# A change to a kernel

A Trainium2 kernel in raw Bass. Each change is traced through the code before it is run; then its result is given, and at the end why.

## The inputs

From the reference program:

~~~python
D_MODEL = 1024
BATCH = 1
SEQ = 256
DEPTH = 2
HEAD_DIM = 64
N_HEADS = D_MODEL // HEAD_DIM
SB_HEADS = N_HEADS // 4
DIL_HEADS = N_HEADS - SB_HEADS
DIL_PATTERNS = ((128, 1), (512, 4), (2048, 16))
DIL_GROUP_HEADS = DIL_HEADS // len(DIL_PATTERNS)
OUT_WIDTH = (SB_HEADS + DIL_GROUP_HEADS) * HEAD_DIM
BLOCK = 128
N_BUCKETS = 32
MAX_DISTANCE = 2048
D_FF = 2816
RWKV_HEAD = 64
RWKV_HEADS = D_MODEL // RWKV_HEAD
D_DECAY_LORA = 64
D_AAA_LORA = 64
D_GATE_LORA = 160
NORM_EPS = 1e-6
GN_EPS = 64e-5
NEG_INF = -1e30
N_EVEN = (DEPTH + 1) // 2
N_ODD = DEPTH // 2
D_PLE = 256
D_POOL = 512
D_CONV = D_MODEL - D_POOL
POOL_WINDOWS = (2, 4, 8, 16)
N_POOL_GROUPS = len(POOL_WINDOWS)
POOL_GROUP_DIM = D_POOL // N_POOL_GROUPS
CONV_WIDTH = 31
D_IN_PROJ = D_POOL + 2 * D_CONV
D_FF_DENSE = 2816
N_EXPERTS = 8
TOP_K = 2
D_FF_EXPERT = 3584
N_DENSE = (DEPTH + 1) // 2
N_MOE = DEPTH // 2
DEEPNORM_ALPHA = (2.0 * DEPTH) ** 0.25
DEEPNORM_BETA = (8.0 * DEPTH) ** -0.25
def setup_inputs(seed=0):
    out = dict(first_inputs(seed))
    for name, value in second_inputs(seed + 1).items():
        if name != "x":
            out[name + "_2"] = value
    return out
def setup_inputs(seed=0):
    import zlib
    import numpy as np
    out = dict(_drawn_inputs(seed))
    spreads = {}
    factors = {'attn_q_norm': 7.901,
     'attn_k_norm': 7.716,
     'rw_w1': 8.0,
     'rw_w2': 8.0,
     'rw_a2': 2.903,
     'rw_kk': 80.579,
     'rw_lnx_b': 8.0,
     'pool_scale_2': 23.347,
     'conv_b_2': 6.582,
     'conv_ln_g_2': 27.573,
     'conv_ln_b_2': 29.994}
    for name, (base, spread) in spreads.items():
        noise = np.random.default_rng([zlib.crc32(name.encode()), seed]).standard_normal(out[name].shape)
        drawn = base * np.exp(spread * noise) if base else spread * noise
        out[name] = __import__('jax').numpy.asarray(drawn.astype(out[name].dtype))
    for name, factor in factors.items():
        out[name] = (out[name] * factor).astype(out[name].dtype)
    return out
~~~

## The kernel

This version passes the check below. Parts that the changes do not touch are left out, as marked.

~~~python
from contextlib import ExitStack
import numpy as np
import concourse.bass as bass
from concourse import mybir
F32 = mybir.dt.float32
F32R = mybir.dt.float32r
ALU = mybir.AluOpType
ACT = mybir.ActivationFunctionType
AX_X = mybir.AxisListType.X
P = 128
D = 1024
T = 256
KT = D // P
TT = T // P
# ... lines 15 to 18 left out
UNIT = KT * CHUNK
HEAD = 64
# ... lines 21 to 33 left out
POOL_WINDOWS = (2, 4, 8, 16)
# ... lines 35 to 38 left out
RAW_SLOTS = 3
MORE_SLOTS = 2
MORE_RAW_AT = 9 * KT * T
AFTER_MIXES = {("rw_wo", 3): ("rw_wv", 3, 4), ("ffn_w_gate", 33): ("rw_wk", 3, 7), ("ffn_w_up", 33): ("rw_wr", 3, 8)}
# ... lines 43 to 68 left out
def constant_arrays():
    row, col = np.arange(P)[:, None], np.arange(P)[None, :]
    c = np.zeros((P, N_CONST), np.float32)
    def put(name, value):
        at = CONST_AT[name]
# ... lines 74 to 85 left out
    before = (row < col).astype(np.float32)
    stick = np.concatenate([before, np.ones((P, P), np.float32), before], axis=1)
    dil = []
    for tile in range(TT):
        keys = np.arange(P * (tile + 1))[None, :]
# ... lines 91 to 102 left out
    count = np.stack([1.0 / np.minimum(t + 1.0, w) for w in POOL_WINDOWS]).astype(np.float32)
    count = np.broadcast_to(count.reshape(1, -1), (P, 4 * T))
# ... lines 105 to 116 left out
    def several(name, first, n, split=True):
# ... lines 118 to 156 left out
class Track:
    def __init__(self, semaphore):
        self.semaphore, self.value, self.count, self.counted = semaphore, {}, 0, False
    def step(self, name):
        self.count += 1
        if self.counted:
            assert self.value[name] == self.count, (name, self.value[name], self.count)
        else:
            assert name not in self.value, name
            self.value[name] = self.count
        return self.semaphore, 1
    def at(self, name):
        return self.semaphore, self.value[name] if self.counted else 1
    def recount(self):
        self.count, self.counted = 0, True
class Uncounted:
# ... lines 173 to 175 left out
    scalar_tensor_tensor = tensor_copy = tensor_reduce = reciprocal = memset = wait_ge = then_inc = silent
# ... lines 177 to 183 left out
class Kernel:
    def __init__(self, nc, ctx, dram, out):
# ... lines 186 to 208 left out
        at = nc.sbuf_base
        self.xn = sb("normed_T", KT * T)
        other_hi = nc.alloc_sbuf_tensor_at("other_source_hi", [P, KT * T], F32R, offset=at)
        at = nc.sbuf_base
# ... lines 213 to 215 left out
        self.arena = sb("arena", ARENA)
# ... lines 217 to 221 left out
        self.std, self.rstd, self.mean = sb("std", T), sb("rstd", T), sb("mean", T)
        self.crowded = sb("crowded", 1, mybir.dt.int32)
        self.bank = [ctx.enter_context(nc.psum_tensor(f"bank{i}", [P, 512], F32)) for i in range(8)]
        more = [self.arena[:, MORE_RAW_AT + i * UNIT:MORE_RAW_AT + (i + 1) * UNIT] for i in range(MORE_SLOTS)]
# ... lines 226 to 243 left out
        self.rw_mm, self.rw_act, self.rw_dve = track("rwkv_lora_done"), track("rwkv_evicted"), track("rwkv_mixed")
# ... lines 245 to 249 left out
        self.pair_fin = [track(f"pair{i}_finished") for i in range(PAIRS)]
# ... lines 251 to 271 left out
    def place_units(self):
        first = min(n for n, (name, _, _) in enumerate(self.stream) if name.startswith("exp_"))
        self.first_wide = first
        turn = [RAW_SLOTS + i for i in range(MORE_SLOTS)] + [(first - len(AFTER_MIXES) + i) % RAW_SLOTS for i in range(RAW_SLOTS)]
        self.slot, self.landing, self.before = [], [], []
        held = [[] for _ in self.raw_slots]
        placed = 0
        for n, (name, i, _) in enumerate(self.stream):
# ... lines 280 to 297 left out
    def col(self, name, i=0):
        return self.param[:, PARAM_AT[name] + i:PARAM_AT[name] + i + 1]
    def con(self, name):
        at = CONST_AT[name]
        return self.const[:, at:at + dict(CONSTS)[name]]
# ... lines 303 to 307 left out
        at = slice((j % HALVES) * HALF, (j % HALVES + 1) * HALF)
# ... lines 309 to 319 left out
        before = [j for j, (m, _) in enumerate(k.halves) if m < n]
# ... lines 321 to 345 left out
def mm(k, dst, lhsT, rhs, start, stop, shared=False):
    return k.pe.matmul(dst, lhsT, rhs, start=start, stop=stop, skip_group_check=shared)
def mm3(k, dst, w, at, src, src_at, start, stop, shared, moving_weights=False):
    for i, (a, b) in enumerate(((0, 0), (0, 1), (1, 0))):
        lhsT, rhs = (src[b][:, src_at], w[a][:, at]) if moving_weights else (w[a][:, at], src[b][:, src_at])
        ins = mm(k, dst, lhsT, rhs, start and i == 0, stop and i == 2, shared)
# ... lines 352 to 369 left out
        ins = mm(k, k.bank[bank][:, 0:T], k.con("ones"), blk(k.sq, i), i == 0, i == n_k - 1)
    ins.then_inc(*k.norm_sums.step((f, "square")))
def root_scalar(k, f, bank, n, eps):
    k.act.wait_ge(*k.norm_sums.at((f, "square")))
    k.act.activation(k.std[:, :], k.bank[bank][:, 0:T], ACT.Sqrt, bias=k.con(eps),
                     scale=1.0 / n).then_inc(*k.norm_roots.step((f, "std")))
def root_vector(k, f):
    k.dve.wait_ge(*k.norm_roots.at((f, "std")))
    k.dve.reciprocal(k.rstd[:, :], k.std[:, :]).then_inc(*k.normed.step((f, "rstd")))
    k.dve.wait_ge(*k.normed.at((f, "rstd")))
# ... lines 380 to 387 left out
        ins = mm(k, k.bank[bank][:, 0:T], k.con("ones"), blk(z, i), i == 0, i == n_k - 1)
# ... lines 389 to 406 left out
def norm_to_x_scalar(k, f, z, gain, bias, layer):
    layer_norm_scalar(k, f, z, 4, KT)
    for i in range(KT):
        k.act.wait_ge(*k.normed.at((f, "scaled", i)))
        k.act.activation(blk(k.x, i), blk(z, i), ACT.Identity, bias=k.col(bias, layer * KT + i),
                         scale=1.0).then_inc(*k.x_normed.step((f, i)))
# ... lines 413 to 417 left out
def source_from_norm_scalar(k, fill, f, z, bias, layer, high):
    for i in range(KT):
        k.act.wait_ge(*k.normed.at((f, "scaled", i)))
        k.act.activation(high(i), blk(z, i), ACT.Identity, bias=k.col(bias, layer * KT + i),
                         scale=1.0).then_inc(*k.src_hi.step((fill, i)))
    for i in range(KT):
        k.act.activation(blk(k.x, i), blk(z, i), ACT.Identity, bias=k.col(bias, layer * KT + i),
                         scale=1.0).then_inc(*k.x_normed.step((f, i)))
# ... lines 426 to 449 left out
def ffn_tensor(k, f, tr, names, first, n, late=False):
    gate_name, up_name, down_name = names
    for i in range(n):
        banks = unit_banks(k, i)
        for part, name in ((0, gate_name), (1, up_name)):
            for s in range(2):
                j = k.half[name, first + i, s]
                k.pe.wait_ge(k.w_ready, j + 1)
                for b in range(2):
                    if s == 0 and i >= 2:
                        k.pe.wait_ge(*tr.hidden.at((f, i - 1, b, ("gate_sum", "bank")[part])))
                    if part == 1 and s == 0 and i == 1 and b == 1 and late:
                        k.pe.wait_ge(*k.norm_roots.at((f, "std")))
# ... lines 463 to 471 left out
        if late and i == 0:
            k.pe.wait_ge(k.consts_landed, 16)
            k.pe.wait_ge(*k.square_sum.at((f, 1)))
            mm(k, k.bank[7][:, 0:T], k.con("ones"), blk(k.sq, 0), True, True).then_inc(*k.norm_sums.step((f, "square")))
# ... lines 476 to 492 left out
def ffn_scalar(k, f, tr, names, first, n, late=False):
    gate_name, up_name, down_name = names
    def silus(i):
        for b in range(2):
            piece = blk(k.act_buf, 2 * (i % 2) + b)
            k.act.wait_ge(*tr.hidden.at((f, i, b, "gate" if late else "gate_sum")))
            k.act.activation(piece, piece, ACT.Silu).then_inc(*tr.gates.step((f, i, b, "silu")))
    def low(i, b, tile, part):
        bank = unit_banks(k, i)[b][part]
        k.act.copy(blk(tile, 2 * (i % 2) + b), bank[:, T:2 * T]).then_inc(*tr.gates.step((f, i, b, ("gate", "up")[part])))
# ... lines 503 to 527 left out
def ffn_vector(k, f, tr, names, first, n, late=False):
    gate_name, up_name, down_name = names
    def rooted(i, b, tile, before, name):
        j = 2 * (i % 2) + b
        k.dve.wait_ge(*tr.hidden.at((f, i, b, before)))
        k.dve.tensor_tensor(blk(tile, j), blk(tile, j), k.rstd[:, :], ALU.mult).then_inc(*tr.hidden.step((f, i, b, name)))
    def total(i, b, tile, part, name):
        piece = blk(tile, 2 * (i % 2) + b)
        k.dve.wait_ge(*tr.gates.at((f, i, b, ("gate", "up")[part])))
# ... lines 537 to 591 left out
def half_ffn_scalar(k, which, before):
    f = f"half{which}"
    for i in range(KT):
# ... lines 595 to 603 left out
        k.act.activation(blk(k.source[0], i), blk(k.x, i), ACT.Copy,
                         scale=k.col("ffn_norm", which * KT + i)).then_inc(*k.src_hi.step((f, i)))
# ... lines 606 to 633 left out
def project_tensor(k, name, i, bank, fill=None, tokens_first=False, between=None):
# ... lines 635 to 664 left out
        self.Q, self.K, self.V = k.arena[:, 0:A], k.arena[:, A:2 * A], k.arena[:, 2 * A:3 * A]
        at = 3 * A
        self.bias = k.arena[:, at:at + GROUP_HEADS * N_GROUPS * N_LOGIT]
# ... lines 668 to 676 left out
        self.slot = [self.work[:, 8 * T + i * cols:8 * T + (i + 1) * cols] for i in range(4)]
# ... lines 678 to 698 left out
def attention_tensor(k):
    a = AttentionTiles(k)
    for i in range(12):
# ... lines 702 to 714 left out
        for u in NORM_AFTER.get(i, ()):
            if u >= 5:
                k.pe.wait_ge(*k.at_act.at(("root", u - 2)))
# ... lines 718 to 747 left out
    at = slice((MERGED_AT + 2 * u + s) * T, (MERGED_AT + 2 * u + s + 1) * T)
    for c in blocks:
        ins = mm3(k, k.bank[OUT_BANKS[c // 2]][:, (c % 2) * T:(c % 2 + 1) * T], k.weights(j), slice(c * P, (c + 1) * P),
                  k.source, at, u == 0 and s == 0 and c % 2 == 0, u == 1 and s == 1, True)
# ... lines 752 to 756 left out
    bank = k.bank[SUMS_BANK]
# ... lines 758 to 760 left out
        ins = mm(k, bank[:, T + tt:T + tt + 1], k.sq[:, tt * P:(tt + 1) * P], k.con("ones")[:, 0:1], True, True)
    ins.then_inc(*k.norm_sums.step(("attn", "square")))
def stick_scores_tensor(k, a, h):
    rows, block, bank = slice(HEAD * (h % 2), HEAD * (h % 2) + HEAD), h // 2, k.bank[h]
# ... lines 765 to 771 left out
    bank, plus, between = k.bank[h], a.slot[h][:, N_LOGIT:2 * N_LOGIT], a.slot[h][:, 2 * N_LOGIT:3 * N_LOGIT]
# ... lines 773 to 779 left out
    rows, bank, wt = slice(HEAD * (h % 2), HEAD * (h % 2) + HEAD), k.bank[h], a.slot[h][:, 3 * N_LOGIT:4 * N_LOGIT]
# ... lines 781 to 826 left out
def attention_scalar(k):
# ... lines 828 to 833 left out
    k.act.mul(a.minus, k.con("ident"), -1.0).then_inc(*k.at_act.step("minus"))
    for i in range(12):
        split_hi(k, "attn_w_in", i, 0)
        if i == 3:
            for h in range(SB_HEADS):
                soft = a.slot[h][:, 0:N_LOGIT]
                k.act.wait_ge(*k.at_act.at(("exp", h)))
                k.act.activation(soft, soft, ACT.Ln, bias=k.con("one"), scale=1.0).then_inc(*k.at_act.step(("ln", h)))
# ... lines 842 to 848 left out
        bank = k.bank[unit_bank(i)]
# ... lines 850 to 864 left out
        if i == 2:
# ... lines 866 to 869 left out
            for h in range(SB_HEADS):
                soft = a.slot[h][:, 0:N_LOGIT]
                k.act.wait_ge(*k.at_act.at(("abs", h)))
                k.act.activation(soft, soft, ACT.Exp, scale=-1.0).then_inc(*k.at_act.step(("exp", h)))
# ... lines 874 to 878 left out
        for u in NORM_AFTER.get(i, ()):
            if u >= 5:
                k.act.wait_ge(*k.at_dve.at(("root", u - 2)))
            k.act.wait_ge(*k.at_mm.at(("head_sum", u)))
            k.act.activation(a.norm_tiles(u)[0], k.bank[6 + u % 2][:, :], ACT.Sqrt, scale=1.0 / HEAD)\
                .then_inc(*k.at_act.step(("root", u)))
# ... lines 885 to 923 left out
def attention_vector(k):
# ... lines 925 to 930 left out
    for i in range(12):
# ... lines 932 to 949 left out
        if i == 11:
            k.dve.wait_ge(*k.at_pool.at("bias"))
            dilated_logits_vector(k, a, 0)
        split_lo(k, "attn_w_in", i, 1)
        if i == 1:
            root_vector(k, "attn")
            k.dve.wait_ge(*k.norm_roots.at(("attn", "std_of_token")))
            k.dve.reciprocal(a.rstd_of_token, a.std_of_token).then_inc(*k.normed.step(("attn", "rstd_of_token")))
# ... lines 958 to 964 left out
        for u in NORM_AFTER.get(i, ()):
            s_s, s_r = a.norm_tiles(u)
            unit = a.unit(u)
            k.dve.wait_ge(*k.at_act.at(("root", u)))
            k.dve.reciprocal(s_r, s_s).then_inc(*k.at_dve.step(("root", u)))
            k.dve.wait_ge(*k.at_dve.at(("root", u)))
# ... lines 971 to 1010 left out
def dilated_share_vector(k, a, j):
    for tt in (1, 0):
# ... lines 1013 to 1015 left out
        k.dve.reciprocal(small[:, 3:4], small[:, 2:3]).then_inc(*k.at_dve.step(("inverse", j, tt)))
        k.dve.wait_ge(*k.at_dve.at(("inverse", j, tt)))
        k.dve.tensor_scalar(w4[:, 0:width], w4[:, 0:width], small[:, 3:4], None, ALU.mult)\
            .then_inc(*k.at_dve.step(("share", j, tt)))
def attention_gpsimd(k):
# ... lines 1021 to 1028 left out
        ins = k.pool.tensor_tensor(piece, piece, masked, ALU.add)
    ins.then_inc(*k.at_pool.step("bias"))
    squares_gpsimd(k, "attn")
    k.pool.wait_ge(*k.normed.at(("attn", "least_square")))
    for u in range(3, 9):
        square = head_square(k, u).rearrange("p (b t) -> p b t", b=2)
        least = a.least_square.rearrange("p (o t) -> p o t", o=1).to_broadcast([P, 2, T])
        k.pool.wait_ge(*k.at_act.at(("unit", u)))
        k.pool.tensor_tensor(square, square, least, ALU.add).then_inc(*k.at_pool.step(("squares", u)))
class RwkvTiles:
    def __init__(self, k):
        A = KT * T
        self.ld, self.r, self.kx, self.a = (k.arena[:, i * A:(i + 1) * A] for i in range(4))
        self.g = k.arena[:, 5 * A:6 * A]
        self.xx = self.bonus = k.arena[:, 6 * A:7 * A]
        self.VN = k.arena[:, 10 * A:11 * A]
        self.xm = {MIX_W: self.VN, MIX_A: self.g, MIX_K: k.arena[:, 7 * A:8 * A], MIX_G: self.VN,
                   MIX_R: k.arena[:, 8 * A:9 * A], MIX_V: k.arena[:, 4 * A:5 * A]}
        at = 9 * A
        self.lora = k.arena[:, at:at + 4 * T]
        at += 4 * T
        self.WC = k.arena[:, at:at + KT * T // RW_CHUNK]
        at += KT * T // RW_CHUNK
# ... lines 1052 to 1057 stand in the diff
        self.v = [k.act_buf[:, 2 * i * T:2 * (i + 1) * T] for i in range(2)]
        self.homes = [(w[:, 0:A], w[:, A:2 * A]) for w in (k.w_hi_scratch[:, :], k.w_lo_scratch[:, :])]
        self.ar = k.arena[:, 0:2 * A].rearrange("p (w x) -> p w x", w=2)
MIX_R, MIX_W, MIX_K, MIX_V, MIX_A, MIX_G = range(6)
PAIRS = 2
UNITS = KT // PAIRS
ROUNDS = 26
# ... lines 1065 to 1075 stand in the diff
def claim_bank(k, use):
    n = RW_USES.index(use)
    if n >= 4:
# ... lines 1079 to 1084 stand in the diff
            k.pe.wait_ge(*k.rw_act.at(earlier))
    return use_bank(k, use)
def unit_of(tile, u):
    return tile[:, 2 * u * T:(2 * u + 2) * T]
def steps(program, n):
    for _ in range(n):
        next(program)
        yield
def rwkv_project_tensor(k, t, use, name, u, which):
    w = k.raw_unit(name, u)
    k.pe.wait_ge(*k.landed(k.unit[name, u]))
    bank = claim_bank(k, (use, u))
    for j in range(2):
        for kt in range(KT):
# ... lines 1099 to 1105 left out
def key_norm_tensor(k, t, u):
    k.pe.wait_ge(*k.rw_pre_act.at(("squares", u)))
    bank = claim_bank(k, ("norm", u))
    for i in range(2 * TT):
        ins = mm(k, bank[:, 2 * i:2 * i + 2], t.kk2[:, i * P:(i + 1) * P], k.con("head_ones")[:, 0:P:HEAD], True, True)
    ins.then_inc(*k.rw_mm.step(("norm", u)))
def key_inverse_tensor(k, t, u):
    k.pe.wait_ge(*k.rw_pre_dve.at(("inverse", u)))
    bank = claim_bank(k, ("inv", u))
    for i in range(2 * TT):
        ins = mm(k, bank[:, i * P:(i + 1) * P], t.tmp[:, i * P:(i + 1) * P], k.con("ident"), True, True)
    ins.then_inc(*k.rw_mm.step(("inv", u)))
def bonus_tensor(k, t, u):
    k.pe.wait_ge(*k.rw_pre_dve.at(("rk", u)))
    bank = claim_bank(k, ("bonus", u))
# ... lines 1121 to 1126 stand in the diff
    for j in range(2):
        for s in range(TT):
            ins = k.pe.transpose(bank[:, (2 * j + s) * P:(2 * j + s + 1) * P],
                                 blk(t.v[u % 2], j)[:, s * P:(s + 1) * P], k.con("ident"))
    ins.then_inc(*k.rw_mm.step(("turn", u)))
def gate_out_tensor(k, t):
# ... lines 1133 to 1135 left out
    for c in range(0, KT, 2):
        bank = claim_bank(k, ("gate", c // 2))
        for j in range(2):
            for i in range(2):
                ins = mm(k, bank[:, j * T:(j + 1) * T], w[:, i * D + (c + j) * P:i * D + (c + j + 1) * P],
                         t.lora[:, (2 + i) * T:(3 + i) * T], i == 0, i == 1)
                if i == 1 and j == 1:
                    ins.then_inc(*(k.raw_taken.step(("gate_out", 0)) if c == KT - 2 else k.rw_mm.step(("gate", c // 2))))
                yield
def wo_tensor(k, t, u, blocks):
    w = k.raw_unit("rw_wo", u)
    if 0 in blocks:
        k.pe.wait_ge(*k.landed(k.unit["rw_wo", u]))
        claim_bank(k, ("wo", u))
    for kt in blocks:
        k.pe.wait_ge(*k.pair_fin[kt % PAIRS].at((kt, "out")))
        for j in range(2):
            ins = mm(k, use_bank(k, ("wo", u))[:, j * T:(j + 1) * T], w[:, kt * CHUNK + j * P:kt * CHUNK + (j + 1) * P],
                     blk(t.r, kt), kt == 0 and j == 0, kt == KT - 1, True)
            if kt == KT - 1 and j == 1:
                ins.then_inc(*k.raw_taken.step(("rw_wo", u)))
            yield
def dense_tensor(k, t, p):
    u = p + 1
    if u < UNITS:
        keys = rwkv_project_tensor(k, t, "K", "rw_wk", u, MIX_K)
        yield from steps(keys, 4)
    bonus_tensor(k, t, p)
    yield
# ... lines 1165 to 1170 stand in the diff
        rate = rwkv_project_tensor(k, t, "R", "rw_wr", u, MIX_R)
        yield from steps(rate, KT)
        key_norm_tensor(k, t, u)
        yield
        yield from rate
        key_inverse_tensor(k, t, u)
# ... lines 1177 to 1183 stand in the diff
    squares_tensor(k, "rwkv", 4, KT)
    k.pe.wait_ge(*k.norm_roots.at(("rwkv", "std")))
    w_in, w_out = k.raw_unit("lora_in", 0, P, 2 * KT * HEAD), k.raw_unit("lora_out", 0, HEAD, 2 * D)
    k.pe.wait_ge(*k.landed(k.unit["lora_in", 0]))
    for i, which in enumerate((MIX_W, MIX_A)):
        for kt in range(KT):
            k.pe.wait_ge(*k.rw_dve.at((which, kt)))
            ins = mm(k, use_bank(k, ("lora", i))[0:HEAD, 0:T], w_in[:, (i * KT + kt) * HEAD:(i * KT + kt + 1) * HEAD],
                     blk(t.xm[which], kt), kt == 0, kt == KT - 1)
        ins.then_inc(*(k.rw_mm.step(("lora", 0)) if i == 0 else k.raw_taken.step(("lora_in", 0))))
    for _ in rwkv_project_tensor(k, t, "K", "rw_wk", 0, MIX_K):
        pass
    k.pe.wait_ge(*k.landed(k.unit["lora_out", 0]))
    for i in range(2):
        k.pe.wait_ge(*k.rw_act.at(("lora", i)))
        for c in range(0, KT, 2):
            n = 4 * i + c // 2
            bank = claim_bank(k, ("out", n))
            for j in range(2):
                ins = mm(k, bank[:, j * T:(j + 1) * T], w_out[:, i * D + (c + j) * P:i * D + (c + j + 1) * P],
                         t.lora[0:HEAD, i * T:(i + 1) * T], True, True)
            ins.then_inc(*(k.raw_taken.step(("lora_out", 0)) if n == 7 else k.rw_mm.step(("out", n))))
    for _ in rwkv_project_tensor(k, t, "gate_in", "gate_in", 0, MIX_G):
        pass
    key_norm_tensor(k, t, 0)
    for _ in rwkv_project_tensor(k, t, "R", "rw_wr", 0, MIX_R):
        pass
    values = rwkv_project_tensor(k, t, "V", "rw_wv", 0, MIX_V)
    for _ in steps(values, KT):
        pass
    key_inverse_tensor(k, t, 0)
    for _ in values:
        pass
    for p in range(UNITS):
        pairs = [pair_tensor(k, t, PAIRS * p + i, i) for i in range(PAIRS)]
        dense = dense_tensor(k, t, p)
# ... lines 1220 to 1231 stand in the diff
    k.act.wait_ge(*k.raw_taken.at(("rw_wv", u)))
    k.act.copy(t.v[u % 2], use_bank(k, ("V", u))[:, :]).then_inc(*k.rw_act.step(("V", u)))
def turned_scalar(k, t, u):
    k.act.wait_ge(*k.rw_mm.at(("turn", u)))
    k.act.copy(unit_of(t.VN, u), use_bank(k, ("turn", u))[:, :]).then_inc(*k.rw_act.step(("turn", u)))
def keys_scalar(k, t, u):
    k.act.wait_ge(*k.raw_taken.at(("rw_wk", u)))
    k.act.copy(unit_of(t.kx, u), use_bank(k, ("K", u))[:, :]).then_inc(*k.rw_act.step(("K", u)))
# ... lines 1240 to 1242 left out
def key_root_scalar(k, t, u):
    k.act.wait_ge(*k.rw_mm.at(("norm", u)))
    k.act.activation(t.root, use_bank(k, ("norm", u))[:, 0:8], ACT.Sqrt).then_inc(*k.rw_act.step(("norm", u)))
def rate_scalar(k, t, u):
    k.act.wait_ge(*k.raw_taken.at(("rw_wr", u)))
    k.act.copy(unit_of(t.r, u), use_bank(k, ("R", u))[:, :]).then_inc(*k.rw_act.step(("R", u)))
def gate_scalar(k, t, c):
    k.act.wait_ge(*(k.raw_taken.at(("gate_out", 0)) if c == 3 else k.rw_mm.at(("gate", c))))
    k.act.copy(unit_of(t.g, c), use_bank(k, ("gate", c))[:, :]).then_inc(*k.rw_act.step(("gate", c)))
def rwkv_scalar(k):
# ... lines 1253 to 1256 left out
    for i, func in enumerate((ACT.Tanh, ACT.Copy)):
        k.act.wait_ge(*(k.rw_mm.at(("lora", 0)) if i == 0 else k.raw_taken.at(("lora_in", 0))))
# ... lines 1259 to 1261 left out
    for i, (dst, offset) in enumerate(((t.ld, "rw_w0"), (t.a, "rw_a0"))):
        for c in range(0, KT, 2):
            n = 4 * i + c // 2
            k.act.wait_ge(*(k.raw_taken.at(("lora_out", 0)) if n == 7 else k.rw_mm.at(("out", n))))
            for j in range(2):
                ins = k.act.activation(blk(dst, c + j), use_bank(k, ("out", n))[:, j * T:(j + 1) * T], ACT.Sigmoid,
                                       bias=k.col(offset, c + j), scale=1.0)
# ... lines 1269 to 1276 left out
        k.act.activation(unit_of(t.grow, u), unit_of(t.cum, u), ACT.Exp, scale=DECAY_SCALE)
        k.act.activation(unit_of(t.ld, u), unit_of(t.ld, u), ACT.Exp, scale=DECAY_SCALE)
        k.act.activation(unit_of(t.cum, u), unit_of(t.cum, u), ACT.Exp, scale=-DECAY_SCALE)\
# ... lines 1280 to 1302 left out
    for i in range(PAIRS):
        k.act.wait_ge(*k.pair_fin[i].at((KT - PAIRS + i, "out")))
    split_hi(k, "rw_wo", 3)
def key_unit_vector(k, t, u):
    dve, ve = k.dve, k.rw_pre_dve
    dve.wait_ge(*k.rw_act.at(("K", u)))
    for j in range(2):
        ins = dve.tensor_scalar(blk(t.kk, j), blk(t.kx, 2 * u + j), k.col("rw_kk", 2 * u + j), None, ALU.mult)
# ... lines 1311 to 1314 left out
        ins = dve.tensor_scalar(blk(t.tmp, j), blk(t.a, 2 * u + j), -1.0, k.col("rw_ka", 2 * u + j), ALU.add, ALU.mult)
# ... lines 1316 to 1318 left out
def key_inverse_vector(k, t, u):
    dve, ve = k.dve, k.rw_pre_dve
    dve.wait_ge(*k.rw_act.at(("norm", u)))
    dve.tensor_scalar(t.inverse, t.root, 1e-12, None, ALU.max).then_inc(*ve.step(("most", u)))
    dve.wait_ge(*ve.at(("most", u)))
    dve.reciprocal(t.inverse, t.inverse).then_inc(*ve.step(("one_over", u)))
    dve.wait_ge(*ve.at(("one_over", u)))
    spread = t.inverse.rearrange("p (h o) -> p h o", o=1).to_broadcast([P, 8, HEAD])
    dve.tensor_copy(t.tmp.rearrange("p (h c) -> p h c", h=8), spread).then_inc(*ve.step(("inverse", u)))
def key_scaled_vector(k, t, u):
    dve, ve = k.dve, k.rw_pre_dve
    dve.wait_ge(*k.rw_mm.at(("inv", u)))
    dve.tensor_tensor(t.kk, t.kk, use_bank(k, ("inv", u))[:, :], ALU.mult).then_inc(*ve.step(("unit", u)))
# ... lines 1332 to 1348 left out
        ins = dve.scalar_tensor_tensor(blk(t.tmp, j), blk(t.r, c), k.col("rw_rk", c), blk(t.kx, c), ALU.mult, ALU.mult)
# ... lines 1350 to 1356 left out
def bonus_vector(k, t, u):
    k.dve.wait_ge(*k.rw_mm.at(("bonus", u)))
    k.dve.wait_ge(*k.rw_act.at(("V", u)))
    k.dve.tensor_tensor(unit_of(t.bonus, u), use_bank(k, ("bonus", u))[:, :], t.v[u % 2], ALU.mult)\
        .then_inc(*k.rw_pre_dve.step(("bonus", u)))
PREPARED_AT = {9: key_unit_vector, 10: key_rate_vector, 15: key_inverse_vector, 19: key_scaled_vector, 20: decayed_vector,
               21: rate_key_vector, 22: rate_grown_vector, 23: key_shrunk_vector}
def rwkv_vector(k):
# ... lines 1365 to 1374 left out
        for kt in range(KT):
# ... lines 1376 to 1380 left out
    dve.wait_ge(*k.rw_mm.at(("lora", 0)))
# ... lines 1382 to 1386 left out
    for u in range(UNITS):
        dve.wait_ge(*k.rw_act.at(("out", u)))
        for c in (2 * u, 2 * u + 1):
            ins = dve.tensor_tensor_scan(blk(t.cum, c), k.con("restart"), blk(t.ld, c), 0.0, ALU.mult, ALU.add)
# ... lines 1391 to 1393 left out
            .then_inc(*ve.step(("before", u)))
    dve.wait_ge(*k.rw_act.at(("out", 7)))
    key_rate_vector(k, t, 0)
    for step in (key_inverse_vector, key_scaled_vector, decayed_vector, rate_key_vector, rate_grown_vector, key_shrunk_vector):
        step(k, t, 0)
    dve.wait_ge(k.rw_masks_landed, 16)
# ... lines 1400 to 1406 stand in the diff
                bonus_vector(k, t, p)
            if n in PREPARED_AT and u < UNITS:
                PREPARED_AT[n](k, t, u)
    split_lo(k, "rw_wo", 3)
    for v in range(4):
        dve.wait_ge(*k.raw_taken.at(("rw_wo", v)))
        for j in range(2):
            c = 2 * v + j
            dve.tensor_tensor(blk(k.x, c), blk(k.x, c), use_bank(k, ("wo", v))[:, j * T:(j + 1) * T], ALU.add)\
# ... lines 1416 to 1423 left out
    for kt in range(0, KT, PAIRS):
# ... lines 1425 to 1434 left out
def dense(z, size):
# ... lines 1436 to 1438 left out
class PairTiles:
    def __init__(self, k, t, kt, slot):
        first, second = t.homes[slot]
        self.sc_cols = first[:, 0:4 * N_MAT * C]
        self.sc = self.sc_cols.rearrange("p (m i w t) -> p m i w t", i=2, m=N_MAT, w=2)
        self.MabT, self.MrbT = self.sc[:, :, 0, 0, :], self.sc[:, :, 0, 1, :]
        self.MakT, self.MrkT = self.sc[:, :, 1, 0, :], self.sc[:, :, 1, 1, :]
        at = 4 * N_MAT * C
        self.Ti, self.TiT, self.U = (first[:, at + i * N_MAT * C:at + (i + 1) * N_MAT * C] for i in range(3))
        self.lev = [second[:, i * N_MAT * C:(i + 1) * N_MAT * C] for i in range(2)]
        self.KH, self.BH, self.Xs, self.y, self.y2 = (second[:, (2 + i) * T:(3 + i) * T] for i in range(5))
        self.VN = blk(t.VN, kt)
        self.X = [k.sq[:, (slot * 4 + i) * N_MAT * C:(slot * 4 + i + 1) * N_MAT * C] for i in range(4)]
        self.X.append(k.hidden_scratch[:, slot * N_MAT * C:(slot + 1) * N_MAT * C])
        self.S = [t.states[:, (slot * 4 + i) * HEAD:(slot * 4 + i + 1) * HEAD] for i in range(4)]
        self.b = k.bank[2 * slot], k.bank[2 * slot + 1]
        self.bt, self.kt_ = blk(t.a, kt), blk(t.kx, kt)
        self.WC = t.WC[:, kt * 4:(kt + 1) * 4]
        self.ar = t.ar[:, :, kt * T:(kt + 1) * T]
        self.masks, self.kt = t.masks, kt
    def mask(self, i, n=1):
        return self.masks[:, i * C:(i + n) * C].rearrange("p (o t) -> p o t", o=1).to_broadcast([P, N_MAT, n * C])
# ... lines 1461 to 1466 left out
def pair_tensor(k, t, kt, slot):
    z = PairTiles(k, t, kt, slot)
    pe, p, a, d, g = k.pe, k.pair_mm[slot], k.pair_act[slot], k.pair_dve[slot], k.pair_pool[slot]
    b0, b1 = z.b
    head_ones, ident = k.con("head_ones"), k.con("ident")
    if kt >= PAIRS:
        pe.wait_ge(*a.at((kt - PAIRS, "std")))
    pe.wait_ge(*k.rw_pre_dve.at(("ops", kt // PAIRS)))
# ... lines 1475 to 1494 left out
    for li, size in enumerate(LEVELS):
# ... lines 1496 to 1504 left out
        if li == 1:
            pe.wait_ge(*k.rw_act.at(("turn", kt // PAIRS)))
# ... lines 1507 to 1532 left out
    for n in range(4):
        s, c = divmod(n, 2)
        if n > 0:
# ... lines 1536 to 1539 left out
            ins.then_inc(*p.step((kt, "keys", n)))
# ... lines 1541 to 1556 left out
        if n < 3:
            for h in range(2):
                m = 2 * s + h
                mm(k, b0[part(h), 0:HEAD], mat(z.KH, c, m), mat(z.VN, c, m), True, False)
                ins = mm(k, b0[part(h), 0:HEAD], mat(z.BH, c, m), mat(z.U, c, m), False, True)
# ... lines 1562 to 1564 left out
    for s in range(TT):
        for c, h in QUADRANTS:
            m = 2 * s + h
            mm(k, z.b[c][part(h), s * C:(s + 1) * C], mat(z.U, c, m), z.MrbT[part(c), 2 * h + s, :], True, False)
            ins = mm(k, z.b[c][part(h), s * C:(s + 1) * C], mat(z.VN, c, m), z.MrkT[part(c), 2 * h + s, :], False, True)
    ins.then_inc(*p.step((kt, "y")))
    yield
    pe.wait_ge(*d.at((kt, "y")))
# ... lines 1573 to 1579 stand in the diff
    act, p, a, d = k.act, k.pair_mm[slot], k.pair_act[slot], k.pair_dve[slot]
    b0, b1 = z.b
    yield
    yield
    if kt < PAIRS:
        act.wait_ge(*k.rw_zeroed.at("zeros"))
    for li, size in enumerate(LEVELS):
        act.wait_ge(*p.at((kt, "x", li)))
        act.copy(half_columns(z.X[li], size, 0), dense(b0[:, 0:N_MAT * C // 2], size)).then_inc(*a.step((kt, "X", li)))
# ... lines 1589 to 1594 left out
    for n in range(4):
# ... lines 1596 to 1601 left out
        if n == 0:
            act.wait_ge(*p.at((kt, "S", 1)))
            act.copy(z.S[1], b0[:, 0:HEAD]).then_inc(*a.step((kt, "S", 1)))
        if n == 3:
            act.wait_ge(*p.at((kt, "y_states")))
            act.copy(z.y, b0[:, 0:T]).then_inc(*a.step((kt, "y")))
        yield
    yield
    act.wait_ge(*d.at((kt, "centred")))
# ... lines 1611 to 1617 stand in the diff
    dve, p, a, d, g = k.dve, k.pair_mm[slot], k.pair_act[slot], k.pair_dve[slot], k.pair_pool[slot]
    b0, b1 = z.b
    def chained(ins, name):
        ins.then_inc(*d.step((kt, name)))
        dve.wait_ge(*d.at((kt, name)))
    for h in range(2):
# ... lines 1624 to 1631 left out
        for to, at, mask in ((z.Ti, 0, 8), (z.TiT, P, 2)):
# ... lines 1633 to 1638 left out
    earlier = finish_vector(k, t, kt - PAIRS, slot) if kt >= PAIRS else None
    for li, size in enumerate(LEVELS):
# ... lines 1641 to 1649 left out
        dve.tensor_tensor(piece, piece, dense(b1[:, 0:N_MAT * C // 2], size), ALU.add).then_inc(*d.step((kt, "tt", li)))
# ... lines 1651 to 1655 left out
    for n in range(4):
        s, c = divmod(n, 2)
        if n > 0:
            if n == 1:
                dve.wait_ge(*a.at((kt, "Xs")))
            dve.wait_ge(*p.at((kt, "keys", n)))
# ... lines 1662 to 1667 left out
        if n in (1, 2):
            dve.wait_ge(*p.at((kt, "S", n + 1)))
            dve.wait_ge(*(a.at((kt, "S", 1)) if n == 1 else d.at((kt, "S", n))))
            dve.scalar_tensor_tensor(z.S[n + 1], z.S[n], z.WC[:, n:n + 1], b0[:, 0:HEAD], ALU.mult, ALU.add)\
# ... lines 1672 to 1675 left out
    for c in range(2):
        piece = z.y.rearrange("p (s c t) -> p s c t", s=TT, c=2)[:, :, c, :]
        ins = dve.tensor_tensor(piece, z.b[c][:, 0:P].rearrange("p (s t) -> p s t", s=TT), piece, ALU.add)
# ... lines 1679 to 1681 left out
    chained(dve.scalar_tensor_tensor(z.y, b0[:, 0:T], -1.0 / HEAD, z.y, ALU.mult, ALU.add), "centred")
    yield
    if kt >= KT - PAIRS:
        yield from finish_vector(k, t, kt, slot)
def finish_vector(k, t, kt, slot):
# ... lines 1687 to 1696 stand in the diff
    dve.scalar_tensor_tensor(z.y, z.y, k.col("rw_lnx_b", kt), blk(t.bonus, kt), ALU.add, ALU.add)\
        .then_inc(*d.step((kt, "y_bonus")))
    yield
    dve.wait_ge(*d.at((kt, "y_bonus")))
    dve.wait_ge(*k.rw_act.at(("gate", 3)))
    dve.tensor_tensor(blk(t.r, kt), z.y, blk(t.g, kt), ALU.mult).then_inc(*d.step((kt, "out")))
def pair_gpsimd(k, t, kt, slot):
    z = PairTiles(k, t, kt, slot)
# ... lines 1705 to 1707 left out
    def hat(src, name):
        src3 = src.rearrange("p (c t) -> p c t", t=C)
        wc = z.WC.rearrange("p (c o) -> p c o", o=1).to_broadcast([P, T // C, C])
# ... lines 1711 to 1726 left out
    at = ARENA - 4 * TE_TAPS * P
# ... lines 1728 to 1731 left out
        ins = k.pool.tensor_scalar(tap_matrix(k, i), k.con("ident"), k.col("conv_w_2", (layer * CONV_WIDTH + j) * 4 + g),
                                   None, ALU.mult)
# ... lines 1734 to 1736 left out
        at = 0
# ... lines 1738 to 1777 left out
        ins = mm(k, k.bank[g][:, 0:T], w[:, g * P:(g + 1) * P], t.dd[:, g, :], True, True)
# ... lines 1779 to 1809 left out
    j, kt = k.half["w_out_2", 4 * layer + v, s], 2 * v + s
# ... lines 1811 to 1813 left out
        ins = mm3(k, k.bank[c // 2][:, (c % 2) * T:(c % 2 + 1) * T], k.weights(j), slice(c * P, (c + 1) * P),
                  k.source, slice(kt * T, (kt + 1) * T), kt == 0 and c % 2 == 0, kt == KT - 1, True)
# ... lines 1816 to 1826 left out
        bank, two = k.bank[4 + q % 4], slice(2 * (u % 2) * T, 2 * (u % 2) * T + 2 * T)
# ... lines 1828 to 1850 left out
        k.act.activation(blk(t.y, g), blk(t.y, g), ACT.Silu, bias=k.col("conv_ln_b_2", layer * 4 + g), scale=1.0)\
# ... lines 1852 to 1881 left out
    for _ in range(n):
# ... lines 1883 to 1968 left out
        ins = k.pool.tensor_tensor(t.dd[:, i, :], t.sums[i][:, i, PAD_POOL:UP], t.inv[:, i, :], ALU.mult)
# ... lines 1970 to 1987 left out
def per_layer_scalar(k, layer, ready):
    pT, gate, _ = per_layer_tiles(k)
# ... lines 1990 to 2003 left out
def per_layer_vector(k, layer):
    pT, gate, prod = per_layer_tiles(k)
# ... lines 2006 to 2029 left out
        self.logits, self.order, self.first, self.second = (small[:, i * TT * E:(i + 1) * TT * E] for i in range(4))
# ... lines 2031 to 2034 left out
        self.earlier, self.ramp = k.arena[:, 6 * A:6 * A + P], k.arena[:, 6 * A + P:6 * A + 2 * P]
# ... lines 2036 to 2050 left out
    at = PARAM_AT["router_w_2"]
    for kt in range(KT):
        k.pe.wait_ge(*k.x_normed.at((("ln1", 1), kt)))
        ins = mm(k, k.bank[4][0:E, 0:T], k.param[:, at + kt * E:at + (kt + 1) * E], blk(k.x, kt), kt == 0, kt == KT - 1)
# ... lines 2055 to 2058 left out
        ins = mm(k, k.bank[5][:, tt * E:(tt + 1) * E], t.gT[:, tt * P:(tt + 1) * P], k.con("ident")[0:E, 0:E], True, True)
# ... lines 2060 to 2072 left out
def route_scalar(k):
# ... lines 2074 to 2076 left out
    k.act.dma_start(k.arena[:, 6 * A:6 * A + 2 * P], k.dram["moe_tables"]).then_inc(k.moe_landed, 16)
# ... lines 2078 to 2251 left out
class OwnBanks:
# ... lines 2253 to 2256 left out
    def next(self, emptied_by):
        k = self.k
        if len(self.emptied) >= 2:
            k.pe.wait_ge(*self.emptied[-2])
        self.emptied.append(emptied_by)
        return k.bank[6 + len(self.emptied) % 2]
# ... lines 2263 to 2344 left out
def own_tensor(k):
    t = MoeTiles(k)
    mt, sc, ve = k.own_mm, k.own_act, k.own_dve
    ident = k.con("ident")
# ... lines 2349 to 2365 left out
    def turn(n):
# ... lines 2367 to 2415 left out
def own_scalar(k):
# ... lines 2417 to 2419 left out
    def turn(n, spare):
# ... lines 2421 to 2426 left out
    def down(n):
        e, i = divmod(n, EXPERT_UNITS)
        split_both(split_hi, k, EXPERT_DOWN, n)
        if i == EXPERT_UNITS - 1:
# ... lines 2431 to 2434 left out
            for c in range(2):
                k.act.activation(t.y_own[e % 2][0][:, c * 512:(c + 1) * 512], k.bank[2 * (e % 2) + c][:, :], ACT.Copy,
                                 scale=t.own_gate[e % 4]).then_inc(*sc.step(("y", e, c)))
# ... lines 2438 to 2456 left out
def own_vector(k):
# ... lines 2458 to 2460 left out
    def turn(n, spare):
# ... lines 2462 to 2510 left out
def tensor_program(k):
# ... lines 2512 to 2521 left out
    ln_to_x_tensor(k, ("ln2", 0), dense_z(k), lambda c: k.pe.wait_ge(*k.ffn.hidden.at(("dense", "z", c))))
# ... lines 2523 to 2537 left out
def scalar_program(k):
# ... lines 2539 to 2568 left out
    k.act.wait_ge(k.out_written, 16 * 2 * TT)
# ... lines 2570 to 2693 left out
~~~

## The check

Each version is built for the chip and then run in the instruction-level simulator with its race detector on. The run must end, and the outputs must be finite and agree with the reference within bounds. A version can fail by a data race, a semaphore race, a deadlock, NaN or inf, wrong values, a read of memory that it has not written, or a refusal by the build. The simulator fills memory that was never written with NaN and refuses most reads of bytes that still belong to an earlier tile.

## Change 1, to the kernel above

~~~diff
--- before.py
+++ after.py
@@ -1052,6 +1052,8 @@
         self.states = k.arena[:, at:at + PAIRS * 4 * HEAD]
         at += PAIRS * 4 * HEAD
         self.root, self.inverse = k.arena[:, at:at + 8], k.arena[:, at + 8:at + 16]
+        at += 16
+        self.group = [[k.arena[:, at + 8 * i + 4 * j:at + 8 * i + 4 * (j + 1)] for j in range(2)] for i in range(PAIRS)]
         self.masks = k.arena[:, ARENA - N_RW_MASK * RW_CHUNK:ARENA]
         self.tmp, self.kk, self.kk2 = (k.xn[:, 2 * i * T:2 * (i + 1) * T] for i in range(3))
         self.grow, self.cum = k.source_scratch[0][:, :], k.source_scratch[1][:, :]
@@ -1065,11 +1067,13 @@
 RW_USES = [("lora", 0), ("lora", 1), ("K", 0)] + [("out", i) for i in range(8)] + [("gate_in", 0), ("norm", 0), ("R", 0),
                                                                                 ("V", 0), ("inv", 0)]
 for _u in range(1, UNITS):
-    RW_USES += [("K", _u), ("bonus", _u - 1), ("turn", _u - 1)] + [("gate", _c) for _c in range(4) if _u == 1]
+    RW_USES += [("K", _u), ("bonus", _u - 1), ("turn", _u - 1)]
+    RW_USES += [("gate", _c) for _c in range(4)] if _u == 1 else [("spread", _u - 2)]
     RW_USES += [("R", _u), ("norm", _u), ("inv", _u), ("V", _u)]
-RW_USES += [("bonus", UNITS - 1), ("turn", UNITS - 1)] + [("wo", _u) for _u in range(4)]
+RW_USES += [("bonus", UNITS - 1), ("turn", UNITS - 1), ("spread", UNITS - 2)] + [("wo", _u) for _u in range(4)]
 DENSE_STEPS = [4, 5] + [2, 1] * 5 + [2] * 10 + [3, 3, 2]
 LAST_STEPS = [2, 2] + [2, 1] * 5 + [1] * 10 + [2, 2, 1]
+SPREAD_AFTER, SPREAD_ROUND = 12, 5
 GATE_ROUNDS = (8, 9, 10, 11)
 def use_bank(k, use):
     return k.bank[4 + RW_USES.index(use) % 4]
@@ -1079,6 +1083,8 @@
         earlier = RW_USES[n - 4]
         if earlier[0] == "inv":
             k.pe.wait_ge(*k.rw_pre_dve.at(("unit", earlier[1])))
+        elif earlier[0] == "spread":
+            k.pe.wait_ge(*k.pair_fin[PAIRS - 1].at((PAIRS * earlier[1] + PAIRS - 1, "y_scaled")))
         elif earlier[0] == "bonus":
             k.pe.wait_ge(*k.rw_pre_dve.at(earlier))
         else:
@@ -1121,6 +1127,19 @@
     for j in range(2):
         ins = mm(k, bank[:, j * T:(j + 1) * T], k.con("head_ones"), blk(t.tmp, j), True, True)
     ins.then_inc(*k.rw_mm.step(("bonus", u)))
+def spread_bank(k, p, slot):
+    if p == UNITS - 1:
+        return k.bank[2 * slot + 1][:, 0:T]
+    return use_bank(k, ("spread", p))[:, slot * T:(slot + 1) * T]
+def spread_tensor(k, t, p):
+    if p < UNITS - 1:
+        claim_bank(k, ("spread", p))
+    for i in range(PAIRS):
+        z = PairTiles(k, t, PAIRS * p + i, i)
+        k.pe.wait_ge(*k.pair_fin[i].at((z.kt, "spread")))
+        for s in range(TT):
+            ins = mm(k, spread_bank(k, p, i)[:, s * P:(s + 1) * P], z.y2[:, s * P:(s + 1) * P], k.con("ident"), True, True)
+        ins.then_inc(*k.rw_mm.step(("spread", p, i)))
 def turn_values_tensor(k, t, u):
     bank = claim_bank(k, ("turn", u))
     k.pe.wait_ge(*k.rw_act.at(("V", u)))
@@ -1165,6 +1184,10 @@
     turn_values_tensor(k, t, p)
     yield
     if u < UNITS:
+        if p > 0:
+            yield from steps(keys, SPREAD_AFTER - 4)
+            spread_tensor(k, t, p - 1)
+            yield
         yield from keys
         if p == 0:
             yield from gate_out_tensor(k, t)
@@ -1177,7 +1200,12 @@
         yield
         yield from rwkv_project_tensor(k, t, "V", "rw_wv", u, MIX_V)
     else:
-        for v in range(4):
+        first = wo_tensor(k, t, 0, range(0, KT - 2 * PAIRS))
+        yield from steps(first, 7)
+        spread_tensor(k, t, p - 1)
+        yield
+        yield from first
+        for v in range(1, 4):
             yield from wo_tensor(k, t, v, range(0, KT - 2 * PAIRS))
 def rwkv_tensor(k):
     t = RwkvTiles(k)
@@ -1220,12 +1248,16 @@
         for n, count in enumerate(DENSE_STEPS if p < UNITS - 1 else LAST_STEPS):
             for pair in pairs:
                 next(pair)
-            for _ in range(count + (4 if p == 0 and n in GATE_ROUNDS else 0)):
-                next(dense, None)
+            more = (4 if n in GATE_ROUNDS else 0) if p == 0 else (1 if n == SPREAD_ROUND else 0)
+            for _ in range(count + more):
+                next(dense)
+        assert next(dense, None) is None
     for blocks in (range(KT - 2 * PAIRS, KT - PAIRS), range(KT - PAIRS, KT)):
         for v in range(4):
             for _ in wo_tensor(k, t, v, blocks):
                 pass
+            if v == 0 and KT - 1 not in blocks:
+                spread_tensor(k, t, UNITS - 1)
 def values_scalar(k, t, u):
     if u >= 2:
         k.act.wait_ge(*k.rw_pre_dve.at(("bonus", u - 2)))
@@ -1400,7 +1432,7 @@
     for p in range(UNITS):
         u = p + 1
         pairs = [pair_vector(k, t, PAIRS * p + i, i) for i in range(PAIRS)]
-        for n in range(ROUNDS + 4):
+        for n in range(ROUNDS + 6):
             for pair in pairs:
                 next(pair, None)
             if n == 4:
@@ -1573,7 +1605,9 @@
     mm(k, b0[:, 0:T], head_ones, z.y, True, True).then_inc(*p.step((kt, "sum")))
     yield
     pe.wait_ge(*a.at((kt, "y2")))
-    mm(k, b0[:, 0:T], head_ones, z.y2, True, True).then_inc(*p.step((kt, "sum2")))
+    for s in range(TT):
+        ins = mm(k, b0[:, 2 * s:2 * s + 2], z.y2[:, s * P:(s + 1) * P], head_ones[:, 0:P:HEAD], True, True)
+    ins.then_inc(*p.step((kt, "sum2")))
     yield
 def pair_scalar(k, t, kt, slot):
     z = PairTiles(k, t, kt, slot)
@@ -1611,7 +1645,8 @@
     act.activation(z.y2, z.y, ACT.Square).then_inc(*a.step((kt, "y2")))
     yield
     act.wait_ge(*p.at((kt, "sum2")))
-    act.activation(z.y2, b0[:, 0:T], ACT.Sqrt, bias=k.con("eps_gn"), scale=1.0 / HEAD).then_inc(*a.step((kt, "std")))
+    act.activation(t.group[slot][0], b0[:, 0:4], ACT.Sqrt, bias=k.con("eps_gn"), scale=1.0 / HEAD)\
+        .then_inc(*a.step((kt, "std")))
     yield
 def pair_vector(k, t, kt, slot):
     z = PairTiles(k, t, kt, slot)
@@ -1687,10 +1722,16 @@
     z = PairTiles(k, t, kt, slot)
     dve, a, d = k.dve, k.pair_act[slot], k.pair_fin[slot]
     dve.wait_ge(*a.at((kt, "std")))
-    dve.reciprocal(z.y2, z.y2).then_inc(*d.step((kt, "rstd")))
+    root, inverse = t.group[slot]
+    dve.reciprocal(inverse, root).then_inc(*d.step((kt, "rstd")))
+    dve.wait_ge(*d.at((kt, "rstd")))
+    dve.tensor_copy(z.y2.rearrange("p (h c) -> p h c", h=4),
+                    inverse.rearrange("p (h o) -> p h o", o=1).to_broadcast([P, 4, HEAD])).then_inc(*d.step((kt, "spread")))
     yield
-    dve.wait_ge(*d.at((kt, "rstd")))
-    dve.scalar_tensor_tensor(z.y, z.y, k.col("rw_lnx_g", kt), z.y2, ALU.mult, ALU.mult).then_inc(*d.step((kt, "y_scaled")))
+    yield
+    dve.wait_ge(*k.rw_mm.at(("spread", kt // PAIRS, slot)))
+    dve.scalar_tensor_tensor(z.y, z.y, k.col("rw_lnx_g", kt), spread_bank(k, kt // PAIRS, slot), ALU.mult, ALU.mult)\
+        .then_inc(*d.step((kt, "y_scaled")))
     yield
     dve.wait_ge(*d.at((kt, "y_scaled")))
     dve.wait_ge(*k.rw_pre_dve.at(("bonus", kt // PAIRS)))
~~~

### Trace

1. Hunks in order.
 - `RwkvTiles`: 16 new arena columns, `group[slot][j]`, 4 wide each.
 - `RW_USES`: `("spread", u-2)` for u = 2 and 3, plus `("spread", 2)` before the `wo` uses. New constants are 12 and 5.
 - `claim_bank`: a spread bank is freed by `pair_fin[1]` at "y_scaled".
 - `spread_bank` and `spread_tensor`: PE turns `z.y2` against `ident` into PSUM and increments `rw_mm`.
 - `dense_tensor`: spread(p-1) is inserted inside `keys`, or inside `wo` 0.
 - `rwkv_tensor`: one more dense step at round 5, strict `next(dense)`, and the last spread after `wo` 0 of blocks 4 and 5.
 - `rwkv_vector`: `ROUNDS + 6`.
 - `pair_tensor` and `pair_scalar`: the second moment becomes [token, 4] in b0, with its root in `group[slot][0]`.
 - `finish_vector`: a small reciprocal, a broadcast copy into y2, an extra yield, and scaling from PSUM.

2. Space of `group`. Is it clear of its neighbours? A = 2048. `at` = 18432 + 1024 (lora) + 32 (WC) = 19456 + 32 = 19488; states take 2·4·64 = 512, giving 20000; root and inverse give 20016; group ends at 20032. `self.VN` starts at 10A = 20480, and MIX_R ends at 18432. There is no overlap. The raw slots at `MORE_RAW_AT` = 18432 also cover lora, WC and states; their placement lines are partly left out, and the `turn` list gives them to the `exp_` stream. Group's last reader is the broadcast copy before the last "out".

3. Second moment. PE writes `b0[:, 2*s:2*s+2]` with lhsT `z.y2[:, s*P:(s+1)*P]` and rhs `head_ones[:, 0:P:HEAD]`. The result is [token, head] at column 2s+h, the form `key_norm_tensor` uses with kk2. ACT waits on "sum2" and reads `b0[:, 0:4]`: all four columns are written and none is stale. DVE's earlier read of b0 for "centred" precedes ACT's "y2" and hence PE's write.

4. Layout of the spread. `z.y2` viewed as "(h c)" with h=4 gives column (2s+h)·64+c = s·128+channel, on partition token. PE computes out[m, n] = y2[n, s·128+m], that is [channel, token]. `z.y` is viewed as "(s c t)", so its column is s·128+token. The operands match, the values are 1/std, and the gain is still applied per partition.

5. Hazards on y2. DVE overwrites it after `a.at((kt,"std"))`, and ACT issued that after waiting on "sum2", PE's last read. PE reads it after `pair_fin` "spread". The next writer is ACT's Square of kt+2, behind "centred" of kt+2, which DVE issues after its finish of kt; that finish waited on `("spread", p, slot)`. For `group[slot][0]`, the next write is likewise behind that "centred". The reciprocal and the copy are separated by a wait on "rstd", as the Trainium skill (VectorE page) demands for a read after a write on DVE.

6. Bank numbering. Indices: lora 0–1, K0 2, out 3–10, gate_in 11, norm0 12, R0 13, V0 14, inv0 15; K1 16, bonus0 17, turn0 18, gate 19–22, R1 23, norm1 24, inv1 25, V1 26; K2 27, bonus1 28, turn1 29, spread0 30, R2 31, norm2 32, inv2 33, V2 34; K3 35, bonus2 36, turn2 37, spread1 38, R3 39, norm3 40, inv3 41, V3 42; bonus3 43, turn3 44, spread2 45, wo 46–49. Spread0 is in bank 6 after V1; V2 (34) waits for spread0; V3 (42) waits for spread1; wo3 (49, bank 5) waits for `(5, "y_scaled")`. The claim order in dense p is K, bonus, turn, spread(p-1), R, norm, inv, V, which agrees.

7. In p=3, `wo` 0 is claimed before spread2, against the list. Does that share a bank? wo0 is bank 6 (46) and spread2 is bank 5 (45). wo0 waits on V3 and spread2 on inv3, both past. The `start` of the spread matmuls clears bits in bank 5 only, so the open wo0 group in bank 6 keeps its bits.

8. Strict `next(dense)`. Does it raise StopIteration? `rwkv_project_tensor` has j 2 × kt 8; its yield is left out, but a count of 16 agrees with the constants: 16+1+1+16+1+1+16 = 52. DENSE_STEPS is 9+15+20+8 = 52. At p=0 there are 16 gate yields against 4·4. At p=1 and 2 there is one spread yield against one extra. At p=3: 1+1+32+1 = 35 against 4+15+10+5+1 = 35. The final `next(dense, None)` runs each generator to its end.

9. Position of the spread. For p=1 it comes after 4+1+1+8 = 14 yields, so it runs in the 15th step. Cumulative steps are 4, 9, 11, 12, 14, 16, which puts it in round 5. For p=3 it comes after 2+7 = 9, in the 10th step; cumulative 2, 4, 6, 7, 9, 11, again round 5.

10. Deadlock. Finish now has five pieces: spread, empty, scaled, bonus, out. `z.X` has five entries indexed by level and the step list has `[2, 1] * 5`, so there are five levels of two rounds. The line that advances `earlier` is left out. One advance per level gives spread in rounds 2–3 and scaled in rounds 6–7, after PE's round 5, and exactly five advances. Two per level would place scaled at round 4, ahead of PE's spread, where DVE could block PE's pair work. The empty yield and round 5 fit one advance per level. V2 is claimed at dense step 38, about round 17, well past scaled.

11. One bank, two slots. Spread0 puts slot 0 in columns 0:256 and slot 1 in 256:512 of bank 6, and each slot increments on its own. Can DVE read slot 0 while PE writes slot 1? The Trainium skill (PSUM page) makes disjoint columns of one bank a collision. `k.rw_mm.at(("spread", p, 0))` alone does not exclude it. PE's slot-1 matmuls come in round 5, before the pair matmuls of round 6, and MATMULs complete in program order. A level-2 wait of DVE on its pair's PE result therefore orders them, if that wait precedes the advance of `earlier`; those lines are left out. This remains a possible fault, not a shown one.

12. The last spread. Slots use banks 1 and 3, so there is no sharing. PE waits on `(6, "spread")` and `(7, "spread")` after `wo` 0 of blocks 4 and 5, whose "out" comes from levels of p=3. DVE issues both spreads in one round and scaled two advances later, so neither side blocks. DVE's "y" reads of b1 precede its own spread step. Finish needs one more advance than before, and 32 rounds replace 30.

13. Freeing by slot 1 only. `claim_bank` waits for slot 1's "y_scaled". Slot 0's is issued earlier in the same round, and the Trainium skill calls VectorE strict FIFO. `scalar_tensor_tensor` has one PSUM tensor input, which is legal.

14. Weighing. Layout and bank claims close on printed lines; the counts, and y2 and group reuse, close but for the left-out lines named in steps 8 and 10. The riskiest new access is DVE's read of slot 0 in a bank where PE writes slot 1; PE program order and the round placement of step 11 probably close it. The forecast is a pass, with a bank race as the main alternative and a stall second.

Verdict before the run: it passes the check (chance of passing: 71 in 100).

### Result

The version failed with a data race.

~~~text
PsumBankConflict: PSUM bank conflict (core 0): DVE READ(bank6) and the earlier PE WRITE(bank6) both use PSUM bank 6, partitions 0-31, and nothing orders them: the earlier instruction is PE instruction #5314 and engine DVE is only synchronized with PE instructions through #5312.
Prior Instruction I-6097 :  PE Matmult out=[dt.float32@bank6_set+384:[[512, 128], [1, 128]]] in=[dt.float32@consts_set:[[780, 128], [1, 128]], dt.float32@weights_lo_scratch_50_set+3712:[[4096, 128], [1, 128]]] start_tensor_calc=True stop_tensor_calc=True tile_size=(128, 128) tile_position=(0, 0)  update:S[rwkv_lora_done]++1
Current Instruction I-45974 : DVE TensorScalarPtr wait:S[rwkv_lora_done]>=20 out=[dt.float32@weights_hi_scratch_49_set+3328:[[4096, 128], [1, 256]]] in=[dt.float32@weights_hi_scratch_49_set+3328:[[4096, 128], [1, 256]], dt.float32@params_set+136:[[562, 128], [1, 1]], dt.float32@bank6_set:[[512, 128], [1, 256]]] op0=AluOpType.mult reverse0=False op1=AluOpType.mult reverse1=False apply_transpose=False is_tensor_scalar_addr=False is_scalar_tensor_tensor=True is_tensor_tensor_scan=False negate_second_output=False  update:S[pair0_finished]++1
~~~

## Trying a fix

Step 11 found it. Slot 0's scaling on DVE waits for `rwkv_lora_done` >= 20 and is thereby synchronized through PE #5312. Slot 1's write at `bank6_set+384` is #5314. The shared bank needs slot 1's increment before either read, so both should wait for it.

~~~diff
--- before.py
+++ after.py
@@ -1730,5 +1730,5 @@
     yield
     yield
-    dve.wait_ge(*k.rw_mm.at(("spread", kt // PAIRS, slot)))
+    dve.wait_ge(*k.rw_mm.at(("spread", kt // PAIRS, PAIRS - 1)))
     dve.scalar_tensor_tensor(z.y, z.y, k.col("rw_lnx_g", kt), spread_bank(k, kt // PAIRS, slot), ALU.mult, ALU.mult)\
         .then_inc(*d.step((kt, "y_scaled")))
~~~

Slot 1's final matmul increments the semaphore after all four matmuls of the shared spread, so neither DVE read can overlap them. Counts and space stay unchanged. DVE issues both slots' spread copies in one round, before either scaling, so PE can reach the awaited increment without needing a scaling. The last spread waits slightly more but uses separate banks. The main risk is another fault later in the schedule, in the left-out lines that advance the finish. Chance of passing: 85 in 100.

The patched version passed the check.

The run confirms that waiting for slot 1's increment orders both slots' reads after PE's writes; the patched version was not run on a chip. This cures the fault. Slot 0's scaling can no longer start before slot 1's matmuls are done. The last spread did not need that: its slots use banks 1 and 3, so there the wait orders more than necessary. The forecast's claim that DVE issues both copies in one round rests, for every finish except the last, on the left-out line that advances `earlier`.

## Why change 1 failed

The deciding rule, in the message and in the Trainium skill (PSUM), is that two engines must be ordered per bank and quadrant, disjoint columns included. Before the change no such pair existed here: DVE took the inverse from `z.y2` in SBUF, and for the root ACT read `b0`, a bank of the slot's own.

On a chip an overlap raises `PSUM_COLLISION` and mostly gives the reader wrong data; whether the two overlap in time there is not run.

The trace in hindsight. Step 11 asked the right question and named the exact access, then left it as "a possible fault, not a shown one"; step 14 turned that into "PE program order and the round placement of step 11 probably close it". That relied on some later wait of DVE on pair PE work to cover slot 1's matmuls. No printed wait does, and the message shows that none did. Being emitted in an earlier round orders nothing between engines.

The wait printed directly before the read, `k.rw_mm.at(("spread", kt // PAIRS, slot))`, covers only its own slot's matmuls for slot 0, while the address is a half of a shared bank. That was enough to forecast a bank conflict.

Step 13 was not the fault. Slot 0's read stands ahead of slot 1's in VectorE's strict FIFO, and the patched version still frees the bank by slot 1's "y_scaled".

To carry over. When two results share a PSUM bank but are signalled separately, check that every matmul into that bank and quadrant is ordered before or after each read by another engine, not only the matmuls into the columns read. Here slot 1's matmuls come before slot 0's read, so the wait before that read has to cover them. A wait that no printed line supplies should not be assumed from the order of rounds.
